# A change to a kernel

A Trainium2 kernel in raw Bass. Each change is traced through the code before it is run; then its result is given, and at the end why.

## The inputs

From the reference program:

~~~python
D_MODEL = 1024
BATCH = 1
SEQ = 2048
DEPTH = 1
DEC_BATCH = 8
DEC_SEQ = 1
PAST_LEN = 4096
PAGE_SIZE = 128
D_MIX = D_MODEL
D_ATT = D_MIX // 2
D_POOL = D_MIX - D_ATT
N_HEADS = 8
V_DIM = D_ATT // N_HEADS
NOPE_DIM = 64
ROPE_DIM = 32
QK_DIM = NOPE_DIM + ROPE_DIM
Q_LORA = 256
KV_LORA = 128
ROPE_BASE = 10000.0
POOL_WINDOWS = (2, 4, 8, 16)
N_POOL_GROUPS = len(POOL_WINDOWS)
POOL_GROUP = D_POOL // N_POOL_GROUPS
POOL_PREV = max(POOL_WINDOWS) - 1
Q_BLOCK = 128
EPS = 1e-6
SM_SCALE = QK_DIM ** -0.5
OFF_Q = 0
OFF_KV = OFF_Q + Q_LORA
OFF_KR = OFF_KV + KV_LORA
OFF_GA = OFF_KR + ROPE_DIM
OFF_U = OFF_GA + D_ATT
OFF_GP = OFF_U + D_POOL
D_IN = OFF_GP + D_POOL
kernel_name = "hymba_mla_pool_decode_step"
_drawn_inputs = setup_inputs
def setup_inputs(seed: int = 0) -> dict:
    key = jax.random.key(seed)
    ks = jax.random.split(key, 32)
    n_pages = PAST_LEN // PAGE_SIZE
    n_pool_pages = (DEC_BATCH * n_pages * 5) // 4
    f32 = jnp.float32
    nrm = lambda k, shp, s=1.0: jax.random.normal(k, shp, f32) * s
    perm = jax.random.permutation(ks[7], n_pool_pages)[: DEC_BATCH * n_pages]
    return {
        "x_prompt": nrm(ks[0], (BATCH, SEQ, D_MODEL)),
        "x_sample": nrm(ks[1], (DEC_BATCH, DEC_SEQ, D_MODEL)),
        "c_prompt": nrm(ks[2], (BATCH, D_MODEL)),
        "c_sample": nrm(ks[3], (DEC_BATCH, D_MODEL)),
        "cache_ckv": nrm(ks[4], (DEPTH, n_pool_pages, PAGE_SIZE, KV_LORA)),
        "cache_krope": nrm(ks[5], (DEPTH, n_pool_pages, PAGE_SIZE, ROPE_DIM)),
        "state_pool": nrm(ks[6], (DEPTH, DEC_BATCH, POOL_PREV, D_POOL)),
        "page_table": perm.reshape(DEC_BATCH, n_pages).astype(jnp.int32),
        "ada_w": nrm(ks[8], (DEPTH, D_MODEL, 3 * D_MODEL), D_MODEL ** -0.5),
        "ada_b": nrm(ks[9], (DEPTH, 3 * D_MODEL), 0.02),
        "norm_w": 1.0 + nrm(ks[10], (DEPTH, D_MODEL), 0.02),
        "w_in": nrm(ks[11], (DEPTH, D_MODEL, D_IN), D_MODEL ** -0.5),
        "q_norm_w": 1.0 + nrm(ks[12], (DEPTH, Q_LORA), 0.02),
        "w_uq": nrm(ks[13], (DEPTH, Q_LORA, N_HEADS, QK_DIM), Q_LORA ** -0.5),
        "kv_norm_w": 1.0 + nrm(ks[14], (DEPTH, KV_LORA), 0.02),
        "w_uk": nrm(ks[15], (DEPTH, KV_LORA, N_HEADS, NOPE_DIM), KV_LORA ** -0.5),
        "w_uv": nrm(ks[16], (DEPTH, KV_LORA, N_HEADS, V_DIM), KV_LORA ** -0.5),
        "w_pool": nrm(ks[17], (DEPTH, N_POOL_GROUPS, POOL_GROUP, POOL_GROUP), POOL_GROUP ** -0.5),
        "b_pool": nrm(ks[18], (DEPTH, N_POOL_GROUPS, POOL_GROUP), 0.01),
        "pool_scale": 1.0 + nrm(ks[19], (DEPTH, D_POOL), 0.05),
        "w_out": nrm(ks[20], (DEPTH, D_MIX, D_MODEL), D_MIX ** -0.5),
        "final_norm_w": 1.0 + nrm(ks[21], (D_MODEL,), 0.02),
    }
def setup_inputs(seed=0):
    import zlib
    import numpy as np
    out = dict(_drawn_inputs(seed))
    spreads = {}
    factors = {'cache_ckv': 7.106,
     'cache_krope': 8.0,
     'norm_w': 3.021,
     'q_norm_w': 8.0,
     'kv_norm_w': 8.075,
     'b_pool': 8.0,
     'pool_scale': 3.213,
     'final_norm_w': 7.661}
    for name, (base, spread) in spreads.items():
        noise = np.random.default_rng([zlib.crc32(name.encode()), seed]).standard_normal(out[name].shape)
        drawn = base * np.exp(spread * noise) if base else spread * noise
        out[name] = __import__('jax').numpy.asarray(drawn.astype(out[name].dtype))
    for name, factor in factors.items():
        out[name] = (out[name] * factor).astype(out[name].dtype)
    return out
~~~

## The kernel

This version passes the check below. Parts that the changes do not touch are left out, as marked.

~~~python
from contextlib import ExitStack
import numpy as np
import concourse.bass as bass
from concourse import mybir
F32 = mybir.dt.float32
F32R = mybir.dt.float32r
BF16 = mybir.dt.bfloat16
I32 = mybir.dt.int32
U32 = mybir.dt.uint32
ALU = mybir.AluOpType
ACT = mybir.ActivationFunctionType
AX = mybir.AxisListType
P = 128
D = 1024
KC = D // P
S = 2048
NB = S // P
# ... lines 18 to 41 left out
NGRP = NB // GRP
class Map:
    def __init__(self, nc, start):
        self.nc, self.at = nc, start
    def __call__(self, name, shape, dt):
        size = {F32: 4, F32R: 4, BF16: 2, I32: 4, U32: 4}[dt]
        n = int(np.prod(shape[1:])) * size
        t = self.nc.alloc_sbuf_tensor_at(name, list(shape), dt, offset=self.at)
        self.at += (n + 31) // 32 * 32
        assert self.at <= 229344, (name, self.at)
        return t
def exists(n, count):
    return not isinstance(n, int) or 0 <= n < count
def stage_semaphore(nc, sems, name):
    sems.append(nc.alloc_semaphore(name))
    return sems[-1]
def release(nc, sems):
    nc.clear_and_free_semaphores(sems)
    nc.all_engine_barrier()
def peeled(eng, count, body, tail=1):
    body(0)
    with eng.Fori(1, count - tail) as i:
        body(i)
    for i in range(count - tail, count):
        body(i)
def mm3(pe, out, lhs, rhs, first, last):
    pe.matmul(out, lhs[0], rhs[0], start=first, stop=False)
    pe.matmul(out, lhs[0], rhs[1], start=False, stop=False)
    return pe.matmul(out, lhs[1], rhs[0], start=False, stop=last)
def build(nc, t, o):
    x_blocks = t["x_prompt"].rearrange("a (n p) d -> p (a n) d", p=P)
    ckv_out = o[2].rearrange("a b (n p) k -> p (a b n) k", p=P)
    kr_out = o[3].rearrange("a b (n p) k -> p (a b n) k", p=P)
    w_in = t["w_in"].rearrange("a (c p) n -> p (a c) n", p=P)
    mod_d = nc.dram_tensor("mod_scratch", (NC, 3 * D), F32, kind="Internal").ap()
    zs_d = nc.dram_tensor("sample_z_scratch", (DB, DIN), F32, kind="Internal").ap()
    gate_att_d = nc.dram_tensor("gate_att_scratch", (S, DATT), F32, kind="Internal").ap()
    pool_d = nc.dram_tensor("pool_scratch", (NG, P, S), F32, kind="Internal").ap()
    att_d = nc.dram_tensor("att_scratch", (S, DATT), F32, kind="Internal").ap()
    gate_att_blocks = gate_att_d.rearrange("(n p) e -> p n e", p=P)
    keep = Map(nc, BASE)
    ident = keep("ident", [P, P], F32)
    identb = keep("identb", [P, P], BF16)
    mask_q = keep("mask_q", [P, P], BF16)
    mask_k = keep("mask_k", [P, P], BF16)
    ones = keep("ones", [P, P], F32)
    rstd = keep("rstd", [P, NB], F32)
    coef_a = keep("coef_a", [P, KC, NC], F32)
    coef_b = keep("coef_b", [P, KC, NC], F32)
    vec_t = keep("vec_t", [P, 16], F32)
    lat_t = keep("lat_t", [P, 3, S], F32)
    after_lat = keep.at
    hs = [keep("hs_hi", [P, KC, P], F32R), keep("hs_lo", [P, KC, P], F32R)]
    after_hs = keep.at
    m = Map(nc, after_hs)
    wa = [m("wa_hi", [P, KC, LA], F32R), m("wa_lo", [P, KC, LA], F32R)]
    wb_at = m.at
    xt_at = Map(nc, wb_at + 2 * KC * LB * 4)
    xt = xt_at("lat_x", [P, 2, D], F32)
    x_stat = xt_at("x_stat", [P, 2], F32)
    x_junk = xt_at("x_junk", [P, D], BF16)
    after_xt = xt_at.at
    both_sems = []
    x_in = [stage_semaphore(nc, both_sems, "x_in0"), stage_semaphore(nc, both_sems, "x_in1")]
    x_squared, x_var_ready, x_sd_ready, rstd_ready, x_scaled, mod_out = (
        stage_semaphore(nc, both_sems, name)
        for name in ("x_squared", "x_var_ready", "x_sd_ready", "rstd_ready", "x_scaled", "mod_out"))
    def square_x(act, n, b):
        act.wait_ge(x_in[b], 16 * (n // 2 + 1) if isinstance(n, int) else 8 * (n - b) + 16)
        if exists(n - 2, NB):
            act.wait_ge(rstd_ready, n - 1)
        if exists(n - 1, NB):
            act.wait_ge(x_squared, n)
        act.activation(x_junk[:], xt[:, b, :], ACT.Square, accum_out=x_stat[:, b:b + 1]).then_inc(x_squared, 1)
    def x_variance(dve, n, b):
        dve.wait_ge(x_squared, n + 1)
        dve.tensor_scalar(x_stat[:, b:b + 1], x_stat[:, b:b + 1], 1.0 / D, EPS, ALU.mult, ALU.add).then_inc(x_var_ready, 1)
    def x_rms(act, n, b):
        act.wait_ge(x_var_ready, n + 1)
        act.activation(x_stat[:, b:b + 1], x_stat[:, b:b + 1], ACT.Sqrt).then_inc(x_sd_ready, 1)
# ... lines 122 to 130 stand in the diff
        def psum(name, shape):
            return ctx.enter_context(nc.psum_tensor("mod_" + name, shape, F32))
        def sem(name):
            return stage_semaphore(nc, sems, "mod_" + name)
        m = Map(nc, wb_at)
        low, m = m, Map(nc, after_xt)
        xs = m("mod_xs", [DB, D], F32)
        wa_raw = low("wa_raw", [P, KC, LA], F32)
        c_sb = m("c_sb", [NC, D], F32)
        c_act = m("c_act", [P, KC, NC], F32)
        vecs = m("vecs", [16, P], F32)
        bias = m("ada_b_rows", [NC, 3 * D], F32)
        NA = 5
        ada = low("ada", [P, NA, 3 * D], F32)
        mod_at = wb_at + 2 * KC * LB * 4 - 3 * D * 4
        assert low.at <= mod_at
        mod = Map(nc, mod_at)("mod_rows", [NC, 3 * D], F32)
        ss_s = m("xs_ss", [DB, 1], F32)
        rstd_s = m("xs_rstd", [DB, 1], F32)
        masks = m("masks_f32", [P, 2, P], F32)
        junk_s = m("junk_s", [DB, D], F32)
        hs32 = m("hs32", [P, KC, DB], F32)
        ps_mod = psum("ps_mod", [P, 6, 512])
        ps_c = psum("ps_c", [P, 512])
        ps_t = psum("ps_t", [P, 512])
        const_in, masks_in, c_in, small_in, xs_in = sem("const_in"), sem("masks_in"), sem("c_in"), sem("small_in"), sem("xs_in")
        ada_in = [sem(f"ada_in{k}") for k in range(NA)]
        wa_in = sem("wa_in")
        c_turned, c_ready, vec_turned, vec_ready = sem("c_turned"), sem("c_ready"), sem("vec_turned"), sem("vec_ready")
        ada_used, mod_summed, mod_ready, mod_turned = sem("ada_used"), sem("mod_summed"), sem("mod_ready"), sem("mod_turned")
        xs_squared, var_ready, sd_ready, xs_rstd_ready = sem("xs_squared"), sem("var_ready"), sem("sd_ready"), sem("xs_rstd_ready")
        wa_hi_ready, wa_lo_ready = sem("wa_hi_ready"), sem("wa_lo_ready")
        hs_zero, xs_scaled, xs_turned, hs_done, coef_ready = (
            sem("hs_zero"), sem("xs_scaled"), sem("xs_turned"), sem("hs_done"), sem("coef_ready"))
        ada_rows = t["ada_w"].rearrange("a (c p) n -> p (a c) n", p=P)
        block = ctx.enter_context(nc.Block())
        @block.sync
        def _(sp):
            sp.dma_start(ident[:], t["c_ident"]).then_inc(const_in, 16)
            sp.dma_start(c_sb[0:DB, :], t["c_sample"]).then_inc(c_in, 16)
            sp.dma_start(c_sb[DB:NC, :], t["c_prompt"]).then_inc(c_in, 16)
            for k in range(KC):
                if k >= NA:
                    sp.wait_ge(ada_used, k - NA + 1)
                sp.dma_start(ada[:, k % NA, :], ada_rows[:, k, :]).then_inc(ada_in[k % NA], 16)
                if k == NA - 1:
                    sp.dma_start(wa_raw[:], w_in[:, :, 0:LA]).then_inc(wa_in, 16)
                    for n in range(2):
                        sp.dma_start(xt[:, n, :], x_blocks[:, n, :]).then_inc(x_in[n], 16)
                    sp.dma_start(vecs[0:8, :], t["norm_w"].rearrange("a (c p) -> (a c) p", p=P)).then_inc(small_in, 16)
                    sp.dma_start(vecs[8:12, :], t["b_pool"][0]).then_inc(small_in, 16)
                    sp.dma_start(vecs[12:16, :], t["pool_scale"].rearrange("a (c p) -> (a c) p", p=P)).then_inc(small_in, 16)
                    sp.dma_start(bias[:], t["ada_b"].rearrange("a n -> (a n)").partition_broadcast(NC)).then_inc(small_in, 16)
                    sp.dma_start(masks[:, 0, :], t["c_mask_q"]).then_inc(masks_in, 16)
                    sp.dma_start(masks[:, 1, :], t["c_mask_k"]).then_inc(masks_in, 16)
            sp.wait_ge(mod_ready, 6)
            sp.dma_start(mod_d, mod[:]).then_inc(mod_out, 16)
        @block.scalar
        def _(act):
            act.dma_start(xs[:], t["x_sample"].rearrange("b s d -> (b s) d")).then_inc(xs_in, 16)
            act.wait_ge(c_turned, 1)
            act.activation(c_act[:].rearrange("p c n -> p (c n)"), ps_c[:, 0:KC * NC], ACT.Silu).then_inc(c_ready, 1)
            act.wait_ge(xs_in, 16)
            act.activation(junk_s[:], xs[:], ACT.Square, accum_out=ss_s[:]).then_inc(xs_squared, 1)
            act.wait_ge(var_ready, 1)
            act.activation(ss_s[:], ss_s[:], ACT.Sqrt).then_inc(sd_ready, 1)
            act.wait_ge(wa_in, 16)
            act.activation(wa[0][:], wa_raw[:], ACT.Copy).then_inc(wa_hi_ready, 1)
            for n in range(2):
# ... lines 200 to 207 stand in the diff
            for part in hs:
                last = pool.memset(part[:].bitcast(F32), 0.0)
            last.then_inc(hs_zero, 1)
            pool.wait_ge(const_in, 16)
            pool.tensor_copy(identb[:], ident[:])
            pool.wait_ge(masks_in, 32)
            pool.tensor_copy(mask_q[:], masks[:, 0, :])
            pool.tensor_copy(mask_k[:], masks[:, 1, :])
            pool.wait_ge(wa_hi_ready, 1)
            pool.tensor_tensor(wa[1][:], wa_raw[:], wa[0][:].bitcast(F32), ALU.subtract).then_inc(wa_lo_ready, 1)
        @block.vector
        def _(dve):
            dve.wait_ge(vec_turned, 1)
            dve.tensor_copy(vec_t[:], ps_t[:, 0:16]).then_inc(vec_ready, 1)
            dve.wait_ge(xs_squared, 1)
            dve.tensor_scalar(ss_s[:], ss_s[:], 1.0 / D, EPS, ALU.mult, ALU.add).then_inc(var_ready, 1)
            dve.wait_ge(sd_ready, 1)
            dve.reciprocal(rstd_s[:], ss_s[:]).then_inc(xs_rstd_ready, 1)
            dve.wait_ge(xs_rstd_ready, 1)
            dve.tensor_scalar(xs[:], xs[:], rstd_s[:], None, ALU.mult).then_inc(xs_scaled, 1)
            for n in range(2):
# ... lines 229 to 234 stand in the diff
                dve.tensor_tensor(mod[:, g * 512:(g + 1) * 512], ps_mod[0:NC, g, :], bias[:, g * 512:(g + 1) * 512],
                                  ALU.add).then_inc(mod_ready, 1)
            dve.wait_ge(vec_ready, 1)
            dve.wait_ge(mod_turned, 1)
            turned = ps_c[:, 0:2 * KC * NC].rearrange("p (k c n) -> p k c n", k=2, c=KC)
            dve.tensor_copy(coef_b[:], turned[:, 0])
            dve.scalar_tensor_tensor(out=coef_a[:], in0=turned[:, 1], scalar=1.0,
                                     in1=vec_t[:, 0:KC].unsqueeze(2).broadcast_to([P, KC, NC]),
                                     op0=ALU.add, op1=ALU.mult).then_inc(coef_ready, 1)
            dve.wait_ge(coef_ready, 1)
            dve.wait_ge(xs_turned, 1)
            xs_t = ps_t[:, 64:64 + KC * DB].rearrange("p (c b) -> p c b", c=KC)
            dve.tensor_tensor(hs32[:], xs_t, coef_a[:, :, 0:DB], ALU.mult).then_inc(hs_done, 1)
            dve.wait_ge(hs_done, 1)
            dve.tensor_tensor(hs32[:], hs32[:], coef_b[:, :, 0:DB], ALU.add).then_inc(hs_done, 1)
            dve.wait_ge(hs_done, 2)
            dve.wait_ge(hs_zero, 1)
            dve.tensor_copy(hs[0][:, :, 0:DB], hs32[:]).then_inc(hs_done, 1)
            dve.wait_ge(hs_done, 3)
            dve.tensor_tensor(hs[1][:, :, 0:DB], hs32[:], hs[0][:, :, 0:DB].bitcast(F32), ALU.subtract).then_inc(hs_done, 1)
        @block.tensor
        def _(pe):
            pe.wait_ge(const_in, 16)
            pe.wait_ge(c_in, 32)
            for k in range(KC):
                last = pe.transpose(ps_c[:, k * NC:(k + 1) * NC], c_sb[:, k * P:(k + 1) * P], ident[0:NC, 0:NC])
            last.then_inc(c_turned, 1)
            pe.wait_ge(c_ready, 1)
            for k in range(KC):
                pe.wait_ge(ada_in[k % NA], 16 * (k // NA + 1))
                for g in range(6):
                    last = pe.matmul(ps_mod[0:NC, g, :], c_act[:, k, :], ada[:, k % NA, g * 512:(g + 1) * 512],
                                     start=(k == 0), stop=(k == KC - 1))
                    if k == KC - 1:
                        last.then_inc(mod_summed, 1)
                if k < KC - 1:
                    last.then_inc(ada_used, 1)
                if k == KC - 2:
                    pe.wait_ge(small_in, 64)
                    pe.transpose(ps_t[:, 0:16], vecs[:], ident[0:16, 0:16]).then_inc(vec_turned, 1)
            pe.wait_ge(xs_scaled, 1)
            pe.wait_ge(vec_ready, 1)
            for k in range(KC):
                last = pe.transpose(ps_t[:, 64 + k * DB:64 + (k + 1) * DB], xs[:, k * P:(k + 1) * P], ident[0:DB, 0:DB])
            last.then_inc(xs_turned, 1)
            pe.wait_ge(mod_ready, 4)
            for k in range(2 * KC):
                last = pe.transpose(ps_c[:, k * NC:(k + 1) * NC], mod[:, k * P:(k + 1) * P], ident[0:NC, 0:NC])
            last.then_inc(mod_turned, 1)
    wb_map = Map(nc, wb_at)
    wb = [wb_map("wb_hi", [P, KC, LB], F32R), wb_map("wb_lo", [P, KC, LB], F32R)]
    ds = bass.ds
    with ExitStack() as ctx:
        sems = []
        ctx.callback(release, nc, sems)
        def psum(name, shape):
            return ctx.enter_context(nc.psum_tensor("lat_" + name, shape, F32))
        def sem(name):
            return stage_semaphore(nc, sems, "lat_" + name)
        ctx.callback(release, nc, both_sems)
        m = Map(nc, after_xt)
        h32 = m("lat_h32", [P, 2, D], F32)
        hb = [m("lat_h_hi", [P, 2, D], F32R), m("lat_h_lo", [P, 2, D], F32R)]
        wraw = m("lat_wraw", [P, LB], F32)
        lat = m("lat_rows", [P, 2, LA], F32)
        junk = x_junk[:, 0:2 * OFF_KR].rearrange("p (b k) -> p b k", b=2)
        stat = m("lat_stat", [P, 2, 2], F32)
        rot = m("lat_rot", [P, 2, ROPE], F32)
        qn_w = m("qn_w", [P, QL], F32)
        kn_w = m("kn_w", [P, KVL], F32)
        cosk = m("cosk", [P, NB, ROPE], F32)
        sink = m("sink", [P, NB, ROPE], F32)
        zs = m("zs_a", [DB, LA], F32)
        ps_x = psum("ps_x", [P, 2, 2, 512])
        ps_z = psum("ps_z", [P, 2, 512])
        ps_l = psum("ps_l", [P, 512])
        ps_s = psum("ps_s", [P, 512])
        tab_in, wb_in = sem("tab_in"), sem("wb_in")
        x_turned, h_ready, h_hi, h_lo = (
            sem("x_turned"), sem("h_ready"), sem("h_hi"), sem("h_lo"))
        z_done, ss_ready, var_ready, sd_ready, step_done = (
            sem("z_done"), sem("ss_ready"), sem("var_ready"), sem("sd_ready"), sem("step_done"))
        lat_ready, lat_turned, lat_kept = sem("lat_ready"), sem("lat_turned"), sem("lat_kept")
        lat_out = [sem("lat_out0"), sem("lat_out1")]
        wb_hi, wb_lo = sem("wb_hi_ready"), sem("wb_lo_ready")
        zs_done, zs_ready, zs_out = sem("zs_done"), sem("zs_ready"), sem("zs_out")
        NP2 = NB // 2
        block = ctx.enter_context(nc.Block())
        @block.sync
        def _(sp):
            def body(i):
                for b in range(2):
                    n = 2 * i + b
                    if exists(n + 2, NB):
                        sp.wait_ge(x_turned, n + 1)
                        sp.dma_start(xt[:, b, :], x_blocks[:, ds(n + 2, 1), :]).then_inc(x_in[b], 16)
                if isinstance(i, int) and i == 0:
                    sp.dma_start(qn_w[:], t["q_norm_w"].rearrange("a n -> (a n)").partition_broadcast(P)).then_inc(tab_in, 16)
                    sp.dma_start(kn_w[:], t["kv_norm_w"].rearrange("a n -> (a n)").partition_broadcast(P)).then_inc(tab_in, 16)
                    sp.dma_start(cosk[:], t["c_rope_rows"][0]).then_inc(tab_in, 16)
                    sp.dma_start(sink[:], t["c_rope_rows"][1]).then_inc(tab_in, 16)
            peeled(sp, NP2, body)
            sp.wait_ge(zs_ready, 1)
            sp.dma_start(zs_d[:, 0:LA], zs[:]).then_inc(zs_out, 16)
            sp.wait_ge(zs_out, 16)
        @block.scalar
        def _(act):
            def h_high(n, b):
                act.wait_ge(h_ready, n + 1)
                if exists(n - 2, NB):
                    act.wait_ge(z_done, n - 1)
                act.activation(hb[0][:, b, :], h32[:, b, :], ACT.Copy).then_inc(h_hi, 1)
            def keep_lat(n, b):
                act.wait_ge(lat_turned, n + 1)
                act.activation(lat_t[:, :, ds(n * P, P)], ps_l[:, 0:3 * P].rearrange("p (c s) -> p c s", c=3),
                               ACT.Copy).then_inc(lat_kept, 1)
                act.dma_start(ckv_out[:, ds(n, 1), :], lat[:, b, OFF_KV:OFF_KR].unsqueeze(1)).then_inc(lat_out[b], 16)
                act.dma_start(kr_out[:, ds(n, 1), :], lat[:, b, OFF_KR:LA].unsqueeze(1)).then_inc(lat_out[b], 16)
# ... lines 353 to 360 stand in the diff
                        if exists(n - 1, NB):
                            act.wait_ge(ss_ready, n)
                        square_x(act, n + 4, b)
                        act.wait_ge(x_squared, n + 5)
                    act.wait_ge(z_done, n + 1)
                    if exists(n - 2, NB):
                        act.wait_ge(var_ready, n - 1)
                    act.activation(junk[:, b, 0:QL], ps_z[:, b, 0:QL], ACT.Square, accum_out=stat[:, b, 0:1])
                    act.activation(junk[:, b, OFF_KV:OFF_KR], ps_z[:, b, OFF_KV:OFF_KR], ACT.Square,
                                   accum_out=stat[:, b, 1:2]).then_inc(ss_ready, 1)
                    if exists(n - 1, NB):
                        keep_lat(n - 1, 1 - b)
                    act.wait_ge(var_ready, n + 1)
                    act.activation(stat[:, b, :], stat[:, b, :], ACT.Sqrt).then_inc(sd_ready, 1)
                    if exists(n + 4, NB):
                        x_rms(act, n + 4, b)
                act.wait_ge(wb_in, 16 * i + 16)
                act.activation(wb[0][:, ds(i, 1), :], wraw[:].unsqueeze(1), ACT.Copy).then_inc(wb_hi, 1)
# ... lines 379 to 385 stand in the diff
            peeled(act, NP2, body, tail=2)
            keep_lat(NB - 1, 1)
            for b in range(2):
                act.wait_ge(lat_out[b], 16 * NB)
        @block.gpsimd
        def _(pool):
            def h_low(n, b):
                pool.wait_ge(h_hi, n + 1)
                pool.tensor_tensor(hb[1][:, b, :], h32[:, b, :], hb[0][:, b, :].bitcast(F32), ALU.subtract).then_inc(h_lo, 1)
            def body(i):
                for b in range(2):
                    if exists(2 * i + b + 2, NB):
                        h_low(2 * i + b + 2, b)
                pool.wait_ge(wb_hi, i + 1)
                pool.tensor_tensor(wb[1][:, ds(i, 1), :], wraw[:].unsqueeze(1), wb[0][:, ds(i, 1), :].bitcast(F32),
                                   ALU.subtract).then_inc(wb_lo, 1)
                if exists(i + 1, KC):
                    pool.wait_ge(wb_lo, i + 1)
                    load_weights(i + 1)
            def load_weights(i):
                pool.dma_start(wraw[:].unsqueeze(1), w_in[:, ds(i, 1), LA:DIN]).then_inc(wb_in, 16)
            pool.wait_ge(mod_out, 16)
            h_low(0, 0)
            h_low(1, 1)
            load_weights(0)
            peeled(pool, NP2, body)
        @block.vector
        def _(dve):
            def h_values(n, b):
                dve.wait_ge(x_turned, n + 1)
                if exists(n - 2, NB):
                    dve.wait_ge(h_lo, n - 1)
                for c in range(KC):
                    last = dve.tensor_scalar(h32[:, b, c * P:(c + 1) * P], ps_x[:, b, c // 4, (c % 4) * P:(c % 4 + 1) * P],
                                             coef_a[:, c, DB:NC], coef_b[:, c, DB:NC], ALU.mult, ALU.add)
                last.then_inc(h_ready, 1)
            def body(i):
                for b in range(2):
                    n = 2 * i + b
                    if exists(n + 2, NB):
                        h_values(n + 2, b)
                    if exists(n + 4, NB):
                        x_variance(dve, n + 4, b)
                    dve.wait_ge(ss_ready, n + 1)
                    dve.tensor_scalar(stat[:, b, 0:1], stat[:, b, 0:1], 1.0 / QL, EPS, ALU.mult, ALU.add)
                    dve.tensor_scalar(stat[:, b, 1:2], stat[:, b, 1:2], 1.0 / KVL, EPS, ALU.mult, ALU.add).then_inc(var_ready, 1)
                    if exists(n - 2, NB):
                        dve.wait_ge(lat_turned, n - 1)
                        dve.wait_ge(lat_out[b], 32 * i if b == 0 else 32 * i)
                    z = ps_z[:, b, :]
                    dve.tensor_tensor(lat[:, b, OFF_KR:LA], z[:, OFF_KR:LA], cosk[:, ds(n, 1), :].squeeze(1), ALU.mult)
                    dve.tensor_tensor(rot[:, b, 0:16], z[:, OFF_KR + 16:LA], sink[:, ds(n, 1), 0:16].squeeze(1), ALU.mult)
                    dve.tensor_tensor(rot[:, b, 16:32], z[:, OFF_KR:OFF_KR + 16], sink[:, ds(n, 1), 16:32].squeeze(1),
                                      ALU.mult).then_inc(step_done, 1)
                    dve.wait_ge(step_done, 2 * n + 1)
                    dve.tensor_tensor(lat[:, b, OFF_KR:LA], lat[:, b, OFF_KR:LA], rot[:, b, :], ALU.add)
                    dve.wait_ge(sd_ready, n + 1)
                    dve.reciprocal(stat[:, b, :], stat[:, b, :]).then_inc(step_done, 1)
                    if exists(n + 4, NB):
                        x_rstd(dve, n + 4, b)
                    dve.wait_ge(step_done, 2 * n + 2)
                    dve.scalar_tensor_tensor(out=lat[:, b, 0:QL], in0=z[:, 0:QL], scalar=stat[:, b, 0:1], in1=qn_w[:],
# ... lines 448 to 459 stand in the diff
            dve.tensor_copy(zs[:], ps_s[0:DB, 0:LA]).then_inc(zs_ready, 1)
        @block.tensor
        def _(pe):
            def turn_x(n, b):
                pe.wait_ge(x_scaled, n + 1)
                if exists(n - 2, NB):
                    pe.wait_ge(h_ready, n - 1)
                for c in range(KC):
                    last = pe.transpose(ps_x[:, b, c // 4, (c % 4) * P:(c % 4 + 1) * P], xt[:, b, c * P:(c + 1) * P], ident[:])
                last.then_inc(x_turned, 1)
            def turn_lat(n, b):
                pe.wait_ge(lat_ready, n + 1)
                if exists(n - 1, NB):
                    pe.wait_ge(lat_kept, n)
                for c in range(3):
                    last = pe.transpose(ps_l[:, c * P:(c + 1) * P], lat[:, b, c * P:(c + 1) * P], ident[:])
                last.then_inc(lat_turned, 1)
            def body(i):
                for b in range(2):
                    n = 2 * i + b
                    if exists(n + 2, NB):
                        turn_x(n + 2, b)
                    pe.wait_ge(h_lo, n + 1)
                    if exists(n - 2, NB):
                        pe.wait_ge(lat_ready, n - 1)
                    for c in range(KC):
                        cols = slice(c * P, (c + 1) * P)
                        last = mm3(pe, ps_z[:, b, 0:LA], [hb[0][:, b, cols], hb[1][:, b, cols]],
                                   [wa[0][:, c, :], wa[1][:, c, :]], c == 0, c == KC - 1)
                    last.then_inc(z_done, 1)
                    if exists(n - 1, NB):
                        turn_lat(n - 1, 1 - b)
            turn_x(0, 0)
            turn_x(1, 1)
            peeled(pe, NP2, body)
            turn_lat(NB - 1, 1)
            for c in range(KC):
                last = mm3(pe, ps_s[:, 0:LA], [hs[0][:, c, :], hs[1][:, c, :]],
                           [wa[0][:, c, :], wa[1][:, c, :]], c == 0, c == KC - 1)
            last.then_inc(zs_done, 1)
    T = 2 * P
    NS = S // T
    with ExitStack() as ctx:
        sems = []
        ctx.callback(release, nc, sems)
        def psum(name, shape):
            return ctx.enter_context(nc.psum_tensor("mix_" + name, shape, F32))
        def sem(name):
            return stage_semaphore(nc, sems, "mix_" + name)
        m = Map(nc, after_hs)
        u_ext = m("u_ext", [P, NG, PREV + T], F32)
        win = m("win", [P, 2, 2, PREV + T], F32)
        pooled = m("pooled", [P, NG, T], F32)
        gate_p = m("gate_p", [P, NG, T], F32)
        mixed = m("mixed", [P, NG, T], F32)
        gate_a = m("gate_a", [P, 2, DATT], F32)
        assert m.at <= wb_at
        m = Map(nc, wb_map.at)
        hb = [m("mix_h_hi", [P, 2, KC, T], F32R), m("mix_h_lo", [P, 2, KC, T], F32R)]
        xt = m("mix_x", [P, 2, D], F32)
        h32 = m("mix_h32", [P, D], F32)
        w_pool = m("w_pool", [P, NG, P], F32)
        count = m("count", [P, NG, 16], F32)
        early = m("early", [P, 16], F32)
        prev = m("prev", [PREV, DPOOL], F32)
        zs_b = xt[0:DB].rearrange("p b d -> p (b d)")[:, 0:LB]
        ps_x = psum("ps_x", [P, 2, 512])
        ps_u = psum("ps_u", [P, 2, 512])
        ps_a = psum("ps_a", [P, 2, 512])
        ps_y = psum("ps_y", [P, 2, 512])
        ps_z = [ps_a[:, 0, :], ps_a[:, 1, :]]
        x_in = [sem("x_in0"), sem("x_in1")]
        tab_in = sem("tab_in")
        x_scaled, x_turned, h_ready, h_hi, h_lo = (
            sem("x_scaled"), sem("x_turned"), sem("h_ready"), sem("h_hi"), sem("h_lo"))
        u_done, u_kept, win_step, win_ready, pooled_ready, halo_ready = (
            sem("u_done"), sem("u_kept"), sem("win_step"), sem("win_ready"), sem("pooled_ready"), sem("halo_ready"))
        a_done, a_kept, y_done, y_step, mixed_ready = (
            sem("a_done"), sem("a_kept"), sem("y_done"), sem("y_step"), sem("mixed_ready"))
        early_step = sem("early_step")
# ... lines 540 to 547 left out
        def _(sp):
            for b in range(2):
                sp.dma_start(xt[:, b, :], x_blocks[:, b, :]).then_inc(x_in[b], 16)
# ... lines 551 to 553 left out
            def load_x(n, b):
                sp.wait_ge(x_turned, n - 1)
                sp.dma_start(xt[:, b, :], x_blocks[:, ds(n, 1), :]).then_inc(x_in[b], 16)
            def body(s, e):
# ... lines 558 to 560 left out
                for b in range(2):
                    sp.wait_ge(a_kept, 2 * s + b + 1)
                    sp.dma_start(gate_att_blocks[:, ds(2 * s + b, 1), :], gate_a[:, b, :].unsqueeze(1)).then_inc(a_out[b], 16)
                for g in range(NG):
                    sp.wait_ge(mixed_ready, 4 * s + g + 1)
                    sp.dma_start(pool_d[g][:, ds(s * T, T)], mixed[:, g, :]).then_inc(mixed_out[g], 16)
# ... lines 567 to 579 left out
        def _(act):
            def scale_x(n, b):
                act.wait_ge(x_in[b], 8 * (n - b) + 16)
                act.activation(xt[:, b, :], xt[:, b, :], ACT.Copy, scale=rstd[:, ds(n, 1)]).then_inc(x_scaled, 1)
            def h_high(s, e, b):
# ... lines 585 to 587 left out
                act.activation(hb[0][:, e, :, b * P:(b + 1) * P], h32[:].rearrange("p (c s) -> p c s", c=KC),
                               ACT.Copy).then_inc(h_hi, 1)
            def keep_u(s, g):
                act.wait_ge(u_done, 4 * s + g + 1)
                act.wait_ge(halo_ready, 4 * s + g + 1)
                act.activation(u_ext[:, g, PREV:], ps_u[:, g % 2, 0:T], ACT.Copy)
# ... lines 594 to 596 left out
            def body(s, e):
# ... lines 598 to 602 left out
                for b in range(2):
                    if exists(s + 2, NS):
                        scale_x(2 * s + 4 + b, b)
# ... lines 606 to 610 left out
            for b in range(2):
                scale_x(b, b)
            for b in range(2):
                h_high(0, 0, b)
            for b in range(2):
                scale_x(2 + b, b)
# ... lines 617 to 709 left out
        def _(pe):
            def turn_x(n, b):
                pe.wait_ge(x_scaled, n + 1)
                if exists(n - 1, NB):
                    pe.wait_ge(h_ready, n)
                for c in range(KC):
                    last = pe.transpose(ps_x[:, c // 4, (c % 4) * P:(c % 4 + 1) * P], xt[:, b, c * P:(c + 1) * P], ident[:])
# ... lines 717 to 772 left out
        I, j = tiles[k]
# ... lines 774 to 810 left out
    with ExitStack() as ctx:
# ... lines 812 to 868 left out
        def _(sp):
            def load_weights(g):
                one = ds(g, 1)
# ... lines 872 to 875 left out
            def store(h, I):
                sp.wait_ge(att_ready, NGRP * h + I + 1)
                sp.dma_start(att_groups[:, I, :, ds(h, 1), :].squeeze(2), att[:, I % 2]).then_inc(att_out[I % 2], 16)
# ... lines 879 to 894 left out
        def _(act):
            def prepare(g, slot, c):
                cols = slice(c * 512, (c + 1) * 512)
                act.wait_ge(k_done, NGRP * g + c + 1)
                act.activation(kk[slot][0][0:NOPE, cols], ps_k[0:NOPE, :], ACT.Copy).then_inc(k_hi_ready, 1)
                act.wait_ge(q32_ready, NGRP * g + c + 1)
                act.activation(q[slot][0][0:QK, cols], q32[0:QK, c % 2, :], ACT.Copy).then_inc(q_hi_ready, 1)
            def keep_max(g, slot, I):
                act.wait_ge(m_turned, NGRP * g + I + 1)
                act.activation(q[slot][0][QK:QK + 1, I * 512:(I + 1) * 512], ps_k[0:1, :], ACT.Copy).then_inc(m_kept, 1)
            def weights_high(g):
# ... lines 906 to 908 left out
                act.activation(wq[0][:], wq_raw[:], ACT.Copy)
                act.activation(wk[0][:, 0:NOPE], wk_raw[:], ACT.Copy).then_inc(wq_hi_ready, 1)
            def exponentials(h, k):
# ... lines 912 to 917 left out
                act.activation(pt[:, k % 2, 0:n], ps_s[:, k % 2, 0:n], ACT.Exp, scale=SCALE)
                act.activation(ph[0][:, k % 4, 0:n], ps_s[:, k % 2, 0:n], ACT.Exp, scale=SCALE).then_inc(exp_done, 1)
            def values_high(g, slot):
                if exists(g - 2, H):
                    act.wait_ge(pv_done, NT * (g - 1))
                act.activation(vh[slot][0][:, 0:NB * VW].rearrange("p (n c) -> p n c", c=VW), v[:, :, ds(g, 1), :].squeeze(2),
                               ACT.Copy).then_inc(vh_hi_ready, 1)
            def keep_out(h, I):
# ... lines 926 to 928 left out
                act.activation(ot[0:VW, :], ps_o[0:VW, I % 2, :], ACT.Copy).then_inc(ot_ready, 1)
# ... lines 930 to 948 left out
            for c in range(NGRP):
                act.activation(lat_hi[:, :, c * 512:(c + 1) * 512], lat_t[:, :, c * 512:(c + 1) * 512],
                               ACT.Copy).then_inc(lat_hi_ready, 1)
                if c == 0:
                    act.wait_ge(wv_in, 16)
                    act.activation(wv[0][:], wv_raw[:], ACT.Copy).then_inc(wv_hi_ready, 1)
            act.wait_ge(filled, 1)
            for c in range(NGRP):
                cols = slice(c * 512, (c + 1) * 512)
                act.wait_ge(kr_turned, c + 1)
                act.activation(kr_cols[NOPE:QK, cols], (ps_s if c < 2 else ps_p)[0:ROPE, c % 2, :], ACT.Copy).then_inc(kr_copied, 1)
                act.wait_ge(kr_copied, c + 1)
                for e in range(2):
                    last = act.activation(kk[e][0][NOPE:QK, cols], kr_cols[NOPE:QK, cols], ACT.Copy)
# ... lines 963 to 965 left out
            for what, n in first:
                if what == "values":
                    act.wait_ge(v_done, n + 1)
                    act.activation(v[:, n, :, 0:VD], ps_o[:, n % 2, :].rearrange("p (h d) -> p h d", h=H),
                                   ACT.Copy).then_inc(v_kept, 1)
# ... lines 971 to 977 left out
        def _(pool):
# ... lines 979 to 993 left out
            def values_low(g, slot):
                pool.wait_ge(vh_hi_ready, g + 1)
                hi, lo = (part[:, 0:NB * VW].rearrange("p (n c) -> p n c", c=VW) for part in vh[slot])
                pool.tensor_tensor(lo, v[:, :, ds(g, 1), :].squeeze(2), hi.bitcast(F32), ALU.subtract).then_inc(vh_ready, 1)
# ... lines 998 to 1251 left out
    def gather(pool, n, e):
        for tile, rows in ((ck[e], ckv_q), (cr[e], kr_q)):
            pool.indirect_dma_start(tile[:].rearrange("p s k -> p (s k)"), None, rows,
                                    bass.IndirectOffsetOnAxis(ap=page_x[:, n:n + 1], axis=0),
                                    bounds_check=NQ - 1, oob_is_err=True).then_inc(cache_in[e], 16)
    with ExitStack() as ctx:
# ... lines 1258 to 1350 left out
        def _(act):
# ... lines 1352 to 1368 left out
            for n in range(KC):
                act.wait_ge(wo_in[n % NW], 16 * (n // NW + 1))
                act.activation(wo[0][:, n, :], wo_raw[:, n % NW, :], ACT.Copy).then_inc(wo_hi_ready, 1)
# ... lines 1372 to 1532 left out
    with ExitStack() as ctx:
# ... lines 1534 to 1589 left out
        def _(sp):
            def load(n, b):
                sp.dma_start(ar[b][:].unsqueeze(1), att_blocks[:, ds(n, 1), :]).then_inc(r_in[b], 16)
                sp.dma_start(ga[b][:].unsqueeze(1), gate_att_blocks[:, ds(n, 1), :]).then_inc(r_in[b], 16)
                sp.dma_start(pc[b][:], pool_cols[:, :, ds(n * P, P)]).then_inc(r_in[b], 16)
            def load_x(n, b):
                sp.dma_start(xr[b][:].unsqueeze(1), x_blocks[:, ds(n, 1), :]).then_inc(x_in[b], 16)
# ... lines 1597 to 1620 left out
        def _(act):
            def high(n, b):
# ... lines 1623 to 1625 left out
                act.activation(mh[b][:, 0:GRP, :], ps_t[:].rearrange("p (c s) -> p c s", c=GRP), ACT.Copy)
                act.activation(mh[b][:, GRP:, :], pc[b][:], ACT.Copy).then_inc(hi_ready, 1)
# ... lines 1628 to 1633 left out
            def store(n, b):
                act.wait_ge(y_ready, n + 1)
                act.dma_start(y_blocks[:, ds(n, 1), :], y[b][:].unsqueeze(1)).then_inc(y_out[b], 16)
            def keep(s, j):
# ... lines 1638 to 1640 left out
                act.activation(crt[:] if ITEMS[j][0] == "r" else ckt[:, 0, :], ps_c[:, 0, :], ACT.Copy).then_inc(piece_kept[0], 1)
            def body(i, e):
                stride, at = sample_units(i)
                for u in range(UNITS):
# ... lines 1645 to 1657 left out
                    if u == at["exp"]:
                        act.wait_ge(shifted, i + 1)
                        act.activation(crow_s[:, e, :], crow[:, ds(i, 1), :].squeeze(1), ACT.Copy)
                        act.activation(pr[e][:, 0:TPP, :], pr[e][:, 0:TPP, :], ACT.Exp, scale=SCALE)
                        act.activation(pr[e][0:1, TPP, :], pr[e][0:1, TPP, :], ACT.Exp, scale=SCALE).then_inc(exp_ready, 1)
# ... lines 1663 to 1692 left out
        def _(dve):
# ... lines 1694 to 1725 left out
            def head_maxima(s, e):
# ... lines 1727 to 1729 left out
                dve.tensor_tensor(negm[:, e:e + 1], negm[:, e:e + 1], new_col[:, ds(s, 1)], ALU.max).then_inc(negm_ready, 1)
                dve.wait_ge(negm_ready, 2 * s + 2)
                dve.tensor_scalar(diag[:, e, :], ident[0:H, 0:H], negm[:, e:e + 1], -1.0, ALU.mult, ALU.mult).then_inc(diag_ready, 1)
            def shift(s, e):
# ... lines 1734 to 1740 left out
                dve.tensor_tensor(pr[e][0:1, TPP:TPP + 1, :], new_row[:, ds(s, 1), :], negb[0:1, e, :].unsqueeze(1),
# ... lines 1742 to 1745 left out
            def divide(s, e):
# ... lines 1747 to 1749 left out
                dve.tensor_tensor(olat[:, :, ds(s, 1)], ps_o[:, 0:H].unsqueeze(2), rec[:, e, :].unsqueeze(2),
# ... lines 1751 to 1804 left out
        def _(pe):
# ... lines 1806 to 1832 left out
            def score(s, g):
# ... lines 1834 to 1842 left out
                pe.matmul(ps_s[:, at:at + GRP * H], crt[:, k * P:(k + 1) * P], qr[:, ds(s, 1), :, :].squeeze(1),
                          start=True, stop=False, skip_group_check=True)
                for x in range(GRP):
                    last = pe.matmul(ps_s[:, at + x * H:at + (x + 1) * H], ckt[:, j % 2, x * P:(x + 1) * P],
                                     qabs[:, ds(s, 1), :].squeeze(1), start=False, stop=(x == GRP - 1), skip_group_check=True)
# ... lines 1848 to 1958 left out
~~~

## The check

Each version is built for the chip and then run in the instruction-level simulator with its race detector on. The run must end, and the outputs must be finite and agree with the reference within bounds. A version can fail by a data race, a semaphore race, a deadlock, NaN or inf, wrong values, a read of memory that it has not written, or a refusal by the build. The simulator fills memory that was never written with NaN and refuses most reads of bytes that still belong to an earlier tile. The race detector takes semaphore waits and drains, with what follows from them, as order. Queue order serves between TensorE's matmuls and transposes, except in the row-tile case below; on another engine it does not order a compute instruction's write after an earlier compute instruction's read, whatever the distance. It also counts as data races, when nothing orders them, two engines on one PSUM bank and 32-partition quadrant, reads included; two matmuls from different row tiles of one tiling mode into one bank and quadrant; and two Pool instructions in which different Q7 cores both read or both write the same 16 partitions, the cores being counted from each operand's start partition. A wait on an engine's compute instruction covers its earlier compute instructions. Most reads of SBUF or PSUM bytes last written under another tensor's name are refused, padding included.

## Change 1, to the kernel above

~~~diff
--- before.py
+++ after.py
@@ -122,9 +122,9 @@
     def x_rstd(dve, n, b):
         dve.wait_ge(x_sd_ready, n + 1)
         dve.reciprocal(rstd[:, bass.ds(n, 1)], x_stat[:, b:b + 1]).then_inc(rstd_ready, 1)
-    def scale_x(act, n, b):
-        act.wait_ge(rstd_ready, n + 1)
-        act.activation(xt[:, b, :], xt[:, b, :], ACT.Copy, scale=rstd[:, bass.ds(n, 1)]).then_inc(x_scaled, 1)
+    def scale_x(dve, n, b):
+        dve.wait_ge(rstd_ready, n + 1)
+        dve.tensor_scalar(xt[:, b, :], xt[:, b, :], rstd[:, bass.ds(n, 1)], None, ALU.mult).then_inc(x_scaled, 1)
     with ExitStack() as ctx:
         sems = []
         ctx.callback(release, nc, sems)
@@ -200,8 +200,6 @@
                 square_x(act, n, n)
             for n in range(2):
                 x_rms(act, n, n)
-            for n in range(2):
-                scale_x(act, n, n)
         @block.gpsimd
         def _(pool):
             pool.memset(ones[:], 1.0)
@@ -229,6 +227,8 @@
                 x_variance(dve, n, n)
             for n in range(2):
                 x_rstd(dve, n, n)
+            for n in range(2):
+                scale_x(dve, n, n)
             dve.wait_ge(small_in, 64)
             for g in range(6):
                 dve.wait_ge(mod_summed, g + 1)
@@ -353,8 +353,6 @@
             def body(i):
                 for b in range(2):
                     n = 2 * i + b
-                    if exists(n + 3, NB):
-                        scale_x(act, n + 3, 1 - b)
                     if exists(n + 2, NB):
                         h_high(n + 2, b)
                     if exists(n + 4, NB):
@@ -379,7 +377,6 @@
             h_high(0, 0)
             square_x(act, 2, 0)
             x_rms(act, 2, 0)
-            scale_x(act, 2, 0)
             h_high(1, 1)
             square_x(act, 3, 1)
             x_rms(act, 3, 1)
@@ -448,12 +445,15 @@
                                              op0=ALU.mult, op1=ALU.mult)
                     dve.scalar_tensor_tensor(out=lat[:, b, OFF_KV:OFF_KR], in0=z[:, OFF_KV:OFF_KR], scalar=stat[:, b, 1:2],
                                              in1=kn_w[:], op0=ALU.mult, op1=ALU.mult).then_inc(lat_ready, 1)
+                    if exists(n + 4, NB):
+                        scale_x(dve, n + 4, b)
             h_values(0, 0)
             h_values(1, 1)
             x_variance(dve, 2, 0)
-            x_rstd(dve, 2, 0)
-            x_variance(dve, 3, 1)
-            x_rstd(dve, 3, 1)
+            for n in range(2, 4):
+                x_variance(dve, n, n % 2)
+                x_rstd(dve, n, n % 2)
+                scale_x(dve, n, n % 2)
             dve.wait_ge(tab_in, 64)
             peeled(dve, NP2, body, tail=2)
             dve.wait_ge(zs_done, 1)
~~~

### Trace

1. The hunks, in order.
- Hunk 1: the shared `scale_x` moves from an ACT activation to a DVE `tensor_scalar` on `xt[:, b, :]` in place, with pointer scalar `rstd[:, ds(n, 1)]`. It still waits on `rstd_ready` n+1 and increments `x_scaled` by 1.
- Hunk 2: the mod stage's ACT loses `scale_x` for n = 0, 1.
- Hunk 3: the mod stage's DVE gains `scale_x(dve, n, n)` for n = 0, 1, after `x_rstd`.
- Hunk 4: the lat stage's ACT body loses `scale_x(act, n + 3, 1 - b)`.
- Hunk 5: the lat stage's ACT prologue loses `scale_x(act, 2, 0)`.
- Hunk 6: the lat stage's DVE body gains `scale_x(dve, n + 4, b)` at its end. The prologue keeps `x_variance(dve, 2, 0)` as a context line, then loops n = 2, 3 over `x_variance`, `x_rstd`, `scale_x`. It touches `x_stat`, `rstd`, `xt`, `x_squared`, `x_var_ready`, `x_sd_ready`, `rstd_ready`, `x_scaled`.

2. Hunk 1, legality. All operands are fp32 in SBUF, start at partition 0, and the scalar is [128, 1]. The form matches `dve.tensor_scalar(xs[:], xs[:], rstd_s[:], None, ALU.mult)`. The output overlaps the input exactly, so each element is read and written at one address. Inside `Fori` the scalar's offset is a register on DVE. DVE already uses a dynamic `rstd[:, bass.ds(n, 1)]` as an output in `x_rstd`. Whether the builder takes a dynamic pointer scalar on this instruction, the Trainium skill does not say, and the question stays open. No tensor is added, so space is unchanged. The mix stage defines its own `scale_x(n, b)`, which the change does not reach.

3. Hunks 2 and 3, mod stage. The removed ACT block held the waits `rstd_ready >= 1` and `>= 2`; they move with it to DVE. Is `xt[:, 0, :]` overwritten before ACT's Square has read it? `x_variance` waits `x_squared >= n + 1`, which `square_x` increments on that activation, after `x_in[b] >= 16`. DVE has passed both waits before it scales. Is `rstd[:, n]` read stale on the same engine? `dve.wait_ge(rstd_ready, n + 1)` sits between the reciprocal and the scale, which is the semaphore such a read needs. At the end of the stage: `x_squared` = 2, `x_var_ready` = 2, `x_sd_ready` = 2, `rstd_ready` = 2, `x_scaled` = 2, as before. These live in `both_sems` and are released only at the end of the lat stage, so the counts carry over.

4. Hunk 6, DVE prologue, written out:
- (a) `x_variance(dve, 2, 0)`, the context line
- (b) `x_variance(dve, 2, 0)`, first trip of `range(2, 4)`
- (c) `x_rstd(dve, 2, 0)`
- (d) `scale_x(dve, 2, 0)`
- (e) `x_variance(dve, 3, 1)`, then `x_rstd` and `scale_x` for 3.

The variance of block 2 is issued twice. Before the change there was one for each block.

5. What lies between (a) and (b)? Both begin with `dve.wait_ge(x_squared, n + 1)`, value 3. ACT's `square_x(act, 2, 0)` raises `x_squared` to 3, so (a) passes, and (b) passes the same wait with nothing new. Instruction (a) reads and writes `x_stat[:, 0:1]` and increments `x_var_ready` to 3. Instruction (b) reads and writes `x_stat[:, 0:1]` again. No wait on `x_var_ready` and no drain stands between them. The Trainium skill, "VectorE: DVE Perf Modes", warns that the per-op pipeline drain does not make a same-engine read after write safe between consecutive DVE ops. The check also gives no queue order to a write after an earlier read on DVE, and (b) writes what (a) read. So (a) and (b) are unordered accesses to the same 4 bytes per partition, whatever the schedule.

6. What does ACT do meanwhile? `x_rms(act, 2, 0)` waits `x_var_ready >= 3` and then runs `act.activation(x_stat[:, b:b + 1], x_stat[:, b:b + 1], ACT.Sqrt)`. The value 3 is reached by (a) alone. The Sqrt is thus ordered after (a) and not against (b), which increments to 4 and which ACT has not waited for. Instruction (b) waits on nothing from the Sqrt either. A DVE read-and-write and an ACT read-and-write of `x_stat[:, 0:1]` are unordered: a second data race at the same place.

7. Is the wait in step 6 a semaphore race instead? All increments of `x_var_ready` come from DVE, attached to engine instructions on one queue, so the value 3 always belongs to (a). The wait is unambiguous; it covers too little. The finding remains a memory race.

8. The extra increment, carried forward. `x_var_ready` now runs one ahead. `x_rms(act, 3, 1)` waits for 4, which (b) supplies, not (e). `square_x(act, 3, 1)` writes `x_stat[:, 1:2]` by `accum_out`, and the Sqrt follows at once with no wait on that write, and races (e). In the loop, `x_rms(act, n + 4, b)` waits n+5: for block 4 that is 5, supplied by (e) for block 3; for block 15 it is 16, supplied by block 14's variance. There, `var_ready >= n + 1` precedes `x_rms`, and DVE issues `x_variance(n + 4)` before that increment, so a wait on the later instruction covers it. The loop trips are ordered; block 3 is not.

9. Values at block 2, were the race ignored. One order gives sqrt((ss/D + EPS)/D + EPS), about 1/32 of the true rms; the other divides the root by 1024. Both are finite and wrong, so `rstd[:, 2]` spoils rows 256 to 383. This shows only at the comparison of outputs.

10. Does the move deadlock? Prologue: (d) needs `xt[:, 0]` reloaded, which SP does after `x_turned >= 1`, and PE's `turn_x(0, 0)` needs only `x_scaled >= 1`. ACT's `h_high(1, 1)` needs `h_ready >= 2`, given before (a). `square_x(act, 3, 1)` waits `rstd_ready >= 2` and `x_squared >= 3`, both met. Loop: PE's body n starts with `turn_x(n + 2, b)`, waiting `x_scaled >= n + 3`. For n = 0 that is (d), for n = 1 the scale of block 3, for n = 2 DVE's body 0, for n = 13 DVE's body 11, which scales block 15. DVE's body n−2 needs `z_done` n−1 through `ss_ready`, from PE's earlier body. `x_scaled` totals 2 + 2 + 12 = 16, matching `NB`. No cycle forms.

11. The loop's new scale. Block n+4 uses slot b; its load waits `x_turned >= n + 3`, after PE has read block n+2, and `x_squared >= n + 5` orders load and Square before DVE's write. The line `wait_ge(rstd_ready, n + 1)` covers the scalar. ACT loses its `rstd_ready` waits from hunks 4 and 5, but `square_x` keeps `act.wait_ge(rstd_ready, n - 1)`, which protects `x_stat` slot b from being overwritten before the reciprocal of block n−2. With `tail=2` the loop runs i = 1..5, where n+4 reaches 15, in range.

12. Weighing. The build question of step 2 is possible only and has nothing printed against it. The races of steps 5 and 6 on `x_stat[:, 0:1]` are certain on every schedule and arise in the lat stage's prologue, ahead of block 3's race and of the wrong values in step 9. The forecast is that the version builds and the race detector reports a data race at the duplicated `x_variance(dve, 2, 0)`.

Verdict before the run: it fails with a data race (chance of passing: 2 in 100).

### Result

The version failed with a data race.

~~~text
RaceCondition: Single-core race (core 0)
READ(x_stat_64) without proper synchronization with prior op WRITE(x_stat_64) which is DVE instruction #39, but this READ is only synchronized with DVE instructions through #30.
Prior Instruction I-666 : DVE TensorScalarPtr wait:S[x_squared]>=3 out=[dt.float32@x_stat_64_set:[[2, 128], [1, 1]]] in=[dt.float32@x_stat_64_set:[[2, 128], [1, 1]], 0.0009765625, 0.000001] op0=AluOpType.mult reverse0=False op1=AluOpType.add reverse1=False apply_transpose=False is_tensor_scalar_addr=False is_scalar_tensor_tensor=False is_tensor_tensor_scan=False negate_second_output=False  update:S[x_var_ready]++1
Current Instruction I-668 : DVE TensorScalarPtr wait:S[x_squared]>=3 out=[dt.float32@x_stat_64_set:[[2, 128], [1, 1]]] in=[dt.float32@x_stat_64_set:[[2, 128], [1, 1]], 0.0009765625, 0.000001] op0=AluOpType.mult reverse0=False op1=AluOpType.add reverse1=False apply_transpose=False is_tensor_scalar_addr=False is_scalar_tensor_tensor=False is_tensor_tensor_scan=False negate_second_output=False  update:S[x_var_ready]++1
~~~

## Trying a fix

Steps 4 and 5 found this fault. The message's I-666 and I-668, both waiting `x_squared` >= 3 and incrementing `x_var_ready`, are (a) and (b) on `x_stat`. A repair must leave one variance per block; dropping the leftover call before the loop keeps the move.

~~~diff
--- before.py
+++ after.py
@@ -450,5 +450,4 @@
             h_values(0, 0)
             h_values(1, 1)
-            x_variance(dve, 2, 0)
             for n in range(2, 4):
                 x_variance(dve, n, n % 2)
~~~

With the leftover call gone, `x_var_ready` reaches 3 at block 2 and 4 at block 3, so both Sqrt activations in the prologue wait for their own variance, and the count ends at 16. The build already took the register offset on the scalar. The remaining risk is a second race around `xt` in the loop, but `x_squared`, `rstd_ready` and `x_scaled` appear to order every access, without a cycle. Chance of passing: 94 in 100.

The patched version passed the check.

The run confirms that the version builds and that the detector finds no race once `x_variance(dve, 2, 0)` stands only in the loop; the patched version was not run on a chip. The patch cures the fault: the program again scales each statistic once. It adds no wait and keeps every moved `scale_x` on DVE, so no part of the move is given up. No hunk was tested alone, and the printed code shows no second place to mend.

## Why change 1 failed

A DVE instruction that reads what an earlier DVE instruction wrote must be ordered after that write by a semaphore wait or a drain instruction, or by what follows from them. This is the check's rule. The Trainium skill, "VectorE: DVE Perf Modes", warns that the pipeline flush after each DVE op does not by itself make such a read safe. Before the change the variance ran once per block, and for block 2 the next access was ACT's Sqrt behind `x_var_ready >= 3`.

A chip can be harmed (not run). The code lets the second call overlap ACT's Sqrt on the same bytes.

The trace in hindsight. Steps 4 and 5 decided it and hold. The count of step 10, 2 + 2 + 12 = 16 for `x_scaled`, and the trips i = 1..5 of step 11 hold too. The build doubt of step 2 is settled: the failing version reached the race detector, and the patched version passes with the same `scale_x`. The races of steps 6 and 8 and the values of step 9 were not reached by the run; they come from the duplicate, so the patched version lacks them. Its pass agrees with steps 10 and 11.

To carry over. When a diff folds unrolled prologue calls into a loop, write out the context lines together with the loop's trips and check that each in-place statistic step and its semaphore increment occur once per block.
